# Transformer block with attention and mLSTM, then two memory-attention layers, gated FFNs

A Trainium2 kernel in Tile, and a series of changes to it. Each change is traced through the code, then its result is given.

The kernel keeps 256 rows as two residual tiles `h[0]` and `h[1]` and runs a first mixing block, five gated FFNs and two further mixing layers over them. Weight pieces stream through `raw` buffers, are split into high and low float32r parts by the scalar and vector engines, and each linear layer accumulates three products per block in a PSUM bank. The `Order` object is a build-time clock: `mm` and `flip` advance `side.now`, and `side.run` resumes spawned generator tasks, so it fixes the order in which instructions are traced. `boundary` spawns a task that transposes a residual tile and applies gains for the next layer, and `lin` calls `side.until(*ready)` so that this task is traced before its readers. Semaphores and slot waits are then derived from that traced order.

## The inputs

The reference program's inputs, by name, type and shape:

~~~text
x: float32 [1, 256, 1024]
norm_mix_g: float32 [1, 1024]
w_in: float32 [1, 1024, 5640]
conv_w: float32 [1, 4, 1024]
b_igate: float32 [1, 4]
b_fgate: float32 [1, 4]
mlstm_norm_g: float32 [1, 512]
w_proj_a: float32 [1, 512, 1024]
w_proj_b: float32 [1, 512, 1024]
w_out: float32 [1, 1024, 1024]
norm_ffn_g: float32 [1, 1024]
w_gate_up: float32 [1, 1024, 5632]
w_down: float32 [1, 2816, 1024]
norm_final_g: float32 [1024]
mem_2: float32 [1, 256, 1024]
positions_2: int32 [1, 256]
ffn1_norm_2: float32 [2, 1024]
ffn1_w_gate_2: float32 [2, 1024, 2816]
ffn1_w_up_2: float32 [2, 1024, 2816]
ffn1_w_down_2: float32 [2, 2816, 1024]
mix_norm_2: float32 [2, 1024]
mem_norm_2: float32 [2, 1024]
w_in_2: float32 [2, 1024, 2560]
w_mem_kv_2: float32 [2, 1024, 512]
mem_q_norm_2: float32 [2, 64]
mem_k_norm_2: float32 [2, 64]
w_out_2: float32 [2, 1024, 1024]
a_q_norm_2: float32 [1, 64]
a_k_norm_2: float32 [1, 64]
a_rel_bias_2: float32 [1, 12, 257]
b_q_norm_2: float32 [1, 64]
b_k_norm_2: float32 [1, 64]
b_lambda_q1_2: float32 [1, 64]
b_lambda_k1_2: float32 [1, 64]
b_lambda_q2_2: float32 [1, 64]
b_lambda_k2_2: float32 [1, 64]
b_subln_2: float32 [1, 128]
ffn2_norm_2: float32 [2, 1024]
ffn2_w_gate_2: float32 [2, 1024, 2816]
ffn2_w_up_2: float32 [2, 1024, 2816]
ffn2_w_down_2: float32 [2, 2816, 1024]
~~~

## The kernel

This version passes the check below. Parts that the changes do not touch are left out, as marked.

~~~python
import math
from collections import deque
from contextlib import ExitStack
import concourse.bass as bass
import concourse.tile as tile
from concourse import mybir
from concourse._compat import with_exitstack
F32 = mybir.dt.float32
FR = mybir.dt.float32r
BF16 = mybir.dt.bfloat16
I32 = mybir.dt.int32
AF = mybir.ActivationFunctionType
ALU = mybir.AluOpType
AX = mybir.AxisListType
PSUM = bass.MemoryType.PSUM
EPS = 1e-6
LAMBDA_INIT = 0.8 - 0.6 * math.exp(-0.3)
NJ = 11
RAW_BUFS = 3
W_BUFS = 8
C_BUFS = 11
C2_BUFS = 10
SPLIT_AHEAD = 4
LOAD_AHEAD = 2
CRIT = 300
SPLIT_W = 512
C_ID, C_AI = 0, 128
C_INV = 256
C_N = 288
D_TRI, D_ONE, D_COS, D_SIN, D_CAUS, D_MLM, D_CHK = 0, 128, 256, 384, 512, 640, 768
D_N = 896
G_MIX1, G_FFN1B, G_F1, G_MX, G_MEM, G_F2 = 0, 8, 16, 32, 48, 64
G_CONV = 80
G_AQ, G_AK, G_MQ, G_MK, G_SUB = 112, 113, 114, 116, 118
G_FIN = 119
G_N = 127
R_GATE, R_MLG, R_BQ, R_BK, R_LAM, R_FIN = 0, 8, 520, 584, 648, 904
R_N = 1928
class Ready:
    def __init__(self):
        self.at = None
class Order:
    def __init__(self):
        self.now = 0.0
        self.tasks = []
    def ready(self, event, after):
        event.at = self.now + after
    def _due(self, wait):
        if isinstance(wait, float):
            return wait
        at = [e.at for e in wait]
        return math.inf if None in at else max(at, default=0.0)
    def spawn(self, task):
        self.tasks.append([task, self.now])
    def run(self):
        again = True
        while again:
            again = False
            for entry in list(self.tasks):
                if self._due(entry[1]) <= self.now:
                    again = True
                    wait = next(entry[0], None)
                    if wait is None:
                        self.tasks.remove(entry)
                    else:
                        entry[1] = wait if isinstance(wait, list) else self.now + wait
    def tick(self, cost):
        self.now += cost
        self.run()
    def until(self, *events):
        self.run()
        while self._due(events) > self.now:
            nxt = min([self._due(w) for _, w in self.tasks] + [self._due(events)])
            assert nxt < math.inf
            self.now = max(self.now, nxt)
            self.run()
    def finish(self):
        while self.tasks:
            self.now = max(self.now, min(self._due(w) for _, w in self.tasks))
            self.run()
# ... lines 81 to 96 left out
):
# ... lines 98 to 101 left out
    base = ctx.enter_context(tc.tile_pool(name="base", bufs=1))
    sm = ctx.enter_context(tc.tile_pool(name="sm", bufs=4))
    wp = ctx.enter_context(tc.tile_pool(name="wp", bufs=1))
    tmp = ctx.enter_context(tc.tile_pool(name="tmp", bufs=2))
    psg = ctx.enter_context(tc.tile_pool(name="psg", bufs=6, space=PSUM))
    pst = ctx.enter_context(tc.tile_pool(name="pst", bufs=2, space=PSUM))
    def bank():
        return psg.tile([128, 512], F32, tag="g", name="bank")
    def trbank():
        return pst.tile([128, 512], F32, tag="t", name="trbank")
    def mm(out, lhsT, rhs, start, stop):
        pe.matmul(out=out, lhsT=lhsT, rhs=rhs, start=start, stop=stop)
        n = rhs.free_size()
        side.now += n / 2400 if rhs.dtype != F32 else max(n, 128) / 600
    def flip(out, in_, identity=None):
        pe.transpose(out=out, in_=in_, identity=ident if identity is None else identity)
        side.now += 0.11
    def crit():
        return tc.high_priority(offset=CRIT)
    def small(n, name):
        return sm.tile([128, n], F32, tag=f"s{n}", name=name)
    h = [base.tile([128, 1024], F32, name=f"h{t}") for t in range(2)]
    cst = base.tile([128, C_N], F32, name="cst")
    gc = base.tile([128, G_N], F32, name="gc")
    for c in range(2):
        nc.sync.dma_start(out=h[0][:, 512 * c:512 * c + 512], in_=x[0:128, 512 * c:512 * c + 512])
    nc.scalar.dma_start(out=cst, in_=consts)
    nc.scalar.dma_start(out=gc, in_=cols)
    ident = cst[:, C_ID:C_ID + 128]
    anti = cst[:, C_AI:C_AI + 128]
    mhalf = base.tile([128, 16], F32, name="mhalf")
    pool.memset(mhalf, -0.5)
    act.activation(out=small(1, "warm"), in_=mhalf[:, 0:1], func=AF.Square)
    def row_bcast(tile_, lo, n):
        nc.sync.dma_start(out=tile_, in_=rows[0:1, lo:lo + n].to_broadcast([128, n]))
    stream = {"load": 0, "split": 0}
    raws, parts = {}, {}
    NP = weights.shape[0]
    def load_to(n):
        while stream["load"] < min(n, NP):
            i = stream["load"]
            r = wp.tile([128, 2048], F32, tag="raw", bufs=RAW_BUFS, name="raw")
            n_dma = 2 if i == 0 else 1
            for q in range(n_dma):
                w = 2048 // n_dma
                nc.sync.dma_start(out=r[:, w * q:w * q + w], in_=weights[i, :, w * q:w * q + w])
            if i == 1:
                nc.sync.dma_start(out=h[1], in_=x[128:256, :])
            raws[i] = r
            stream["load"] += 1
    def split(hi, lo, src):
        act.copy(out=hi, in_=src)
        dve.tensor_tensor(out=lo, in0=src, in1=hi.bitcast(F32), op=ALU.subtract)
    def split_to(n):
        while stream["split"] < min(n, 2 * NP):
# ... lines 157 to 159 left out
            hi = wp.tile([128, 1024], FR, tag="wh", bufs=W_BUFS, name="wh")
            lo = wp.tile([128, 1024], FR, tag="wl", bufs=W_BUFS, name="wl")
            for s in range(0, 1024, SPLIT_W):
                split(hi[:, s:s + SPLIT_W], lo[:, s:s + SPLIT_W], r[:, 1024 * m + s:1024 * m + s + SPLIT_W])
            parts[i, m] = (hi, lo)
            stream["split"] += 1
    def half(i, m, n):
        split_to(2 * i + m + 1 + SPLIT_AHEAD)
        hi, lo = parts[i, m]
        return hi.rearrange("p (k n) -> p k n", n=n), lo.rearrange("p (k n) -> p k n", n=n)
    def mm3(acc, xh, xl, wh, wl, first, last):
        mm(acc, xh, wh, first, False)
        mm(acc, xh, wl, False, False)
        mm(acc, xl, wh, False, last)
        side.run()
    def lin(u, pieces, k0=0):
        uh, ul, ready = u
        side.until(*ready)
        acc = bank()
        n = len(pieces)
        for a, i in enumerate(pieces):
            for m in range(2):
                wh, wl = half(i, m, 512)
                for kk in range(2):
                    k = k0 + 4 * a + 2 * m + kk
                    mm3(acc, uh[:, k], ul[:, k], wh[:, kk], wl[:, kk],
                        a == 0 and m == 0 and kk == 0, a == n - 1 and m == 1 and kk == 1)
        return acc
    def power(dst, src, n):
        pool.tensor_tensor(out=dst, in0=src, in1=mhalf[:, 0:n], op=ALU.pow)
    def row_rstd(src, prescale=None):
        junk = tmp.tile([128, 1024], F32, tag="sc", bufs=1, name="junk")
        ss = small(1, "ss")
        act.activation(out=junk, in_=src, func=AF.Square, accum_out=ss)
        if prescale is not None:
            dve.tensor_scalar(out=ss, in0=ss, scalar1=prescale, scalar2=prescale, op0=ALU.mult, op1=ALU.mult)
        ms = small(1, "ms")
        dve.tensor_scalar(out=ms, in0=ss, scalar1=1.0 / 1024, scalar2=EPS, op0=ALU.mult, op1=ALU.add)
        r = sm.tile([128, 1], F32, tag="r", bufs=8, name="r")
        power(r, ms, 1)
        return r
    def scaled(src, by, by2=None):
        o = sm.tile([128, 1], F32, tag="rs", bufs=12, name="rs")
        if by2 is None:
            dve.tensor_scalar(out=o, in0=src, scalar1=by, scalar2=None, op0=ALU.mult)
        else:
            dve.tensor_scalar(out=o, in0=src, scalar1=by, scalar2=by2, op0=ALU.mult, op1=ALU.mult)
        return o
    def new_u(t, tag="u"):
        uh = base.tile([128, 8, 128], FR, tag=f"{tag}h{t}", name="uh")
        ul = base.tile([128, 8, 128], FR, tag=f"{tag}l{t}", name="ul")
        return uh, ul, []
    def put_T(u, k0, n, src, gains=None, gain1=None, keep=None):
        uh, ul, _ = u
        b = trbank()
        for i in range(n):
            flip(b[:, 128 * i:128 * i + 128], src[:, 128 * i:128 * i + 128])
        b3 = b.rearrange("p (k n) -> p k n", n=128)[:, 0:n]
        hi, lo = uh[:, k0:k0 + n], ul[:, k0:k0 + n]
        if gains is not None:
            s = tmp.tile([128, 4, 128], F32, tag="uf", name="uf") if keep is None else keep[:, k0:k0 + n]
            dve.tensor_tensor(out=s, in0=b3, op=ALU.mult,
                              in1=gains.unsqueeze(2).to_broadcast([128, n, 128]))
            split(hi, lo, s)
        elif gain1 is not None:
            act.activation(out=hi, in_=b3, func=AF.Copy, scale=gain1)
            dve.scalar_tensor_tensor(out=lo, in0=b3, scalar=gain1, in1=hi.bitcast(F32),
                                     op0=ALU.mult, op1=ALU.subtract)
        else:
            split(hi, lo, b3)
    def boundary(t, src, gains, wait=1.4, keep=None, after=None):
        u = new_u(t)
        ev = Ready()
        u[2].append(ev)
        def task():
            yield wait
            with crit():
                for c in range(2):
                    put_T(u, 4 * c, 4, src[:, 512 * c:512 * c + 512], gains=gains[:, 4 * c:4 * c + 4], keep=keep)
            side.ready(ev, 2.4)
            if after is not None:
                after()
        side.spawn(task())
        return u
    def gcol(lo):
        return gc[:, lo:lo + 8]
    def ffn(*args):
        with tc.tile_pool(name=f"ffn{args[0]}", bufs=2, reuse_waits="tile") as fp:
            ffn_body(fp, *args)
    def ffn_body(fp, p0, u, r, res_scale, finish, during=None):
        rh, r2 = [None, None], [None, None]
        accd = [None, None]
        hidT, hid_ready = {}, {}
        def gup(j):
            return (p0, p0 + 1) if j == 0 else (p0 + 3 * j - 1, p0 + 3 * j)
        def dnp(j):
            return p0 + (3 * j + 4 if j < NJ - 1 else 32)
        def gu(t, j):
            acc = lin(u[t], gup(j))
            ev = Ready()
            if j == 0:
                with crit():
                    rh[t], r2[t] = scaled(r[t], 0.5), scaled(r[t], r[t], 0.5)
            def task():
                with crit():
                    th = fp.tile([128, 256], F32, tag="th", name="th")
                    act.activation(out=th, in_=acc[:, 0:256], func=AF.Tanh, scale=rh[t])
                    dve.scalar_tensor_tensor(out=th, in0=th, scalar=1.0, in1=acc[:, 0:256], op0=ALU.add, op1=ALU.mult)
                    hd = fp.tile([128, 256], F32, tag="hid", name="hid")
                    dve.scalar_tensor_tensor(out=hd, in0=acc[:, 256:512], scalar=r2[t], in1=th, op0=ALU.mult, op1=ALU.mult)
                yield 1.8
                hh = fp.tile([128, 2, 128], FR, tag=f"hh{t}", name="hh")
                hl = fp.tile([128, 2, 128], FR, tag=f"hl{t}", name="hl")
                b = trbank()
                for i in range(2):
                    flip(b[:, 128 * i:128 * i + 128], hd[:, 128 * i:128 * i + 128])
                with crit():
                    split(hh, hl, b[:, 0:256].rearrange("p (k n) -> p k n", n=128))
                hidT[t, j] = hh, hl
                side.ready(ev, 1.3)
            hid_ready[t, j] = ev
            side.spawn(task())
            side.run()
        def dn(t, j, kts=(0, 1)):
            if accd[t] is None:
                accd[t] = [bank(), bank()]
            side.until(hid_ready[t, j])
            hh, hl = hidT[t, j]
            order = [(c, k) for c in range(2) for k in kts] if j == NJ - 1 else [(c, k) for k in kts for c in range(2)]
            for c, k in order:
                wh, wl = half(dnp(j), k, 512)
                mm3(accd[t][c], hh[:, k], hl[:, k], wh[:, c], wl[:, c], j == 0 and k == 0, j == NJ - 1 and k == 1)
        def fin(t):
            for c in range(2):
                sl = h[t][:, 512 * c:512 * c + 512]
                with crit():
                    dve.scalar_tensor_tensor(out=sl, in0=accd[t][c], scalar=res_scale, in1=sl, op0=ALU.mult, op1=ALU.add)
            finish(t)
        for j in range(NJ - 1):
            gu(0, j)
            if j:
                dn(0, j - 1)
            gu(1, j)
            if j:
                dn(1, j - 1)
            if during and j == 5:
                during()
        j = NJ - 1
# ... lines 308 to 316 left out
    def scores(mix, qT, kT, t, n, add, st):
        p = mix.tile([128, 2, 2, 256], F32, tag="p", bufs=2, name="p")
        sums = sm.tile([128, 2, 2], F32, tag="sums", name="sums")
        sb = [bank().rearrange("p (j n) -> p j n", j=2)[:, :, 0:n] for _ in range(2)]
        for j in range(2):
            for a in range(2):
                lo = 64 * a
                mm(sb[a][:, j], lhsT=qT[lo:lo + 64, j, 128 * t:128 * t + 128], rhs=kT[lo:lo + 64, j, 0:n],
                   start=True, stop=add is None)
            if add is not None:
                for a in range(2):
                    lhs, rhs, c0 = add
                    rr = rhs[2 * j + a] if isinstance(rhs, list) else rhs
                    mm(sb[a][:, j, c0:c0 + rr.shape[-1]], lhsT=lhs, rhs=rr, start=False, stop=True)
        for a in range(2):
            s = sb[a]
            nm = small(2, "nm")
            dve.tensor_reduce(out=nm, in_=s, axis=AX.X, op=ALU.max, negate=True)
            for j in range(2):
                act.activation(out=p[:, j, a, 0:n], in_=s[:, j], func=AF.Exp, bias=nm[:, j:j + 1],
                               accum_out=sums[:, j, a:a + 1])
        rs = sm.tile([128, 2, 2], F32, tag="rsum", bufs=10, name="rs")
        dve.reciprocal(out=rs, in_=sums)
# ... lines 340 to 355 left out
    def heads_out(u, k0, st, v):
        b = bank()
        nb = st["n"] // 128
        for a in range(4):
            lo, j = 64 * (a % 2), a // 2
            for kb in range(nb):
                mm(b[lo:lo + 64, 128 * j:128 * j + 128], lhsT=v(kb, a), rhs=st["pt"][:, a * nb + kb],
                   start=kb == 0, stop=kb == nb - 1)
        split(u[0][:, k0:k0 + 2], u[1][:, k0:k0 + 2], b[:, 0:256].rearrange("p (k n) -> p k n", n=128))
    def first_mix(p0):
        with tc.tile_pool(name="mix1", bufs=1, reuse_waits="tile") as mix:
            def big(name, shape=(128, 1024), dt=F32):
                return mix.tile(list(shape), dt, tag="c", bufs=C_BUFS, name=name)
            wg = mix.tile([128, 8, 8], F32, name="wg")
            nc.sync.dma_start(out=wg, in_=w_gates)
            gbias = mix.tile([128, 8], F32, name="gbias")
            row_bcast(gbias, R_GATE, 8)
            identb = mix.tile([128, 128], BF16, name="identb")
            caus = mix.tile([128, 128], BF16, name="caus")
            mlm = mix.tile([128, 128], BF16, name="mlm")
            c1 = mix.tile([128, 512], F32, name="c1")
            mlg = mix.tile([128, 512], F32, name="mlg")
            oh = mix.tile([128, 4, 128], F32, name="oh")
            def constants():
                nc.sync.dma_start(out=c1, in_=consts1[:, 0:512])
                masks = big("masks", (128, 256))
                nc.sync.dma_start(out=masks, in_=consts1[:, D_CAUS:D_CAUS + 256])
                row_bcast(mlg, R_MLG, 512)
                dve.tensor_copy(out=identb, in_=ident)
                dve.tensor_copy(out=caus, in_=masks[:, 0:128])
                dve.tensor_copy(out=mlm, in_=masks[:, 128:256])
                for i in range(4):
                    dve.tensor_copy(out=oh[0:4, i], in_=ident[0:4, i:i + 1].to_broadcast([4, 128]))
            def chain(*parts):
                for f, wait in parts:
                    f()
                    yield wait
            u, r, rh = [], [], []
            gT = mix.tile([128, 256], F32, tag="th", bufs=2, name="gT")
            gz = mix.tile([128, 2, 8], F32, name="gz")
            uf = []
            for t in range(2):
                uf.append(big("uf", (128, 8, 128)))
                def rstd(t=t):
                    r.append(row_rstd(h[t]))
                    rh.append(scaled(r[t], 0.5))
                u.append(boundary(t, h[t], gcol(G_MIX1), 0.0 if t == 0 else 4.0, uf[t], after=rstd))
            def gate_mm():
                for t in range(2):
                    gb = bank()
                    for k in range(8):
                        mm(gb[0:8, 0:128], wg[:, k], uf[t][:, k], k == 0, k == 7)
                    dve.tensor_copy(out=gT[0:8, 128 * t:128 * t + 128], in_=gb[0:8, 0:128])
            def gates0():
                b = trbank()
                for t in range(2):
                    flip(b[:, 8 * t:8 * t + 8], gT[0:8, 128 * t:128 * t + 128], ident[0:8, 0:8])
                for t in range(2):
                    dve.scalar_tensor_tensor(out=gz[:, t], in0=b[:, 8 * t:8 * t + 8], scalar=r[t], in1=gbias,
                                             op0=ALU.mult, op1=ALU.add)
            def g48(name):
                return mix.tile([128, 2, 4], F32, name=name)
# ... lines 418 to 420 left out
            Mrow = mix.tile([128, 256], F32, name="Mrow")
            arow = mix.tile([128, 256], F32, tag="th", bufs=2, name="arow")
            def gates1():
                dve.scalar_tensor_tensor(out=af, in0=fg, scalar=-1.0, in1=fg, op0=ALU.mult, op1=ALU.max)
                act.activation(out=e1, in_=af, func=AF.Exp, scale=-1.0)
                dve.tensor_scalar(out=s1, in0=e1, scalar1=2.0, scalar2=None, op0=ALU.add)
                dve.reciprocal(out=s1, in_=s1)
                dve.tensor_tensor(out=s1, in0=s1, in1=e1, op=ALU.mult)
                dve.tensor_tensor(out=s2, in0=s1, in1=s1, op=ALU.mult)
                dve.tensor_scalar(out=pp, in0=s2, scalar1=1.0 / 19, scalar2=None, op0=ALU.mult)
                for k in (17, 15, 13, 11, 9, 7, 5, 3):
                    dve.scalar_tensor_tensor(out=pp, in0=pp, scalar=1.0 / k, in1=s2, op0=ALU.add, op1=ALU.mult)
                dve.scalar_tensor_tensor(out=pp, in0=pp, scalar=1.0, in1=s1, op0=ALU.add, op1=ALU.mult)
                dve.tensor_scalar(out=pp, in0=pp, scalar1=2.0, scalar2=None, op0=ALU.mult)
                dve.scalar_tensor_tensor(out=logf, in0=fg, scalar=0.0, in1=pp, op0=ALU.min, op1=ALU.subtract)
            def gates2():
                b = bank()
                tri, one = c1[:, D_TRI:D_TRI + 128], c1[:, D_ONE:D_ONE + 128]
                mm(b[:, 0:4], tri, logf[:, 0], True, True)
                mm(b[:, 4:8], tri, logf[:, 1], True, False)
                mm(b[:, 4:8], one, logf[:, 0], False, True)
                b3 = b[:, 0:8].rearrange("p (t n) -> p t n", t=2)
                dve.tensor_copy(out=Ft, in_=b3)
                dve.tensor_tensor(out=at, in0=ig, in1=Ft, op=ALU.subtract)
            def gates3():
                b = trbank()
                for t in range(2):
                    flip(b[0:4, 128 * t:128 * t + 128], at[:, t])
                dve.tensor_copy(out=arow[0:4], in_=b[0:4, 0:256])
                dve.tensor_tensor_scan(out=Mrow[0:4], data0=arow[0:4], data1=arow[0:4], initial=0.0,
                                       op0=ALU.max, op1=ALU.max)
# ... lines 452 to 467 left out
            def conv(w, bl):
# ... lines 469 to 476 left out
                th = mix.tile([128, 256], F32, tag="th", bufs=2, name="th")
# ... lines 478 to 481 left out
            def ml_scores(hd):
# ... lines 483 to 490 left out
                e = mix.tile([128, 512], F32, tag="p", bufs=2, name="e")
                act.activation(out=e[:, 0:256], in_=eb[:, 0:256], func=AF.Exp, scale=-1.0, bias=at[:, 0, hd:hd + 1])
                act.activation(out=e[:, 256:384], in_=eb[:, 256:384], func=AF.Exp, scale=-1.0, bias=at[:, 1, hd:hd + 1])
                pt = mix.tile([128, 384], F32, tag="mpt", bufs=2, name="pt")
# ... lines 495 to 497 left out
            def ml_out(hd):
                if nd[0] is None:
                    nd[0] = big("nd", (128, 2, 4, 130))
                pt = ml.pop(hd)
# ... lines 502 to 507 left out
            def ml_norm(t):
                if yb[0] is None:
                    yb[0] = big("yb", (128, 2, 512))
                num = nd[0][:, t, :, 0:128]
                den = nd[0][:, t, :, 128]
                rd, ms = small(4, "rd"), small(4, "ms4")
                dve.scalar_tensor_tensor(out=rd, in0=den, scalar=-1.0, in1=den, op0=ALU.mult, op1=ALU.max)
                dve.tensor_tensor(out=rd, in0=rd, in1=emt[:, t], op=ALU.max)
                dve.reciprocal(out=rd, in_=rd)
                y = yb[0][:, t].rearrange("p (a n) -> p a n", a=4)
                act.activation(out=y, in_=num, func=AF.Square)
                dve.tensor_reduce(out=ms, in_=y, axis=AX.X, op=ALU.add)
                dve.tensor_tensor(out=ms, in0=ms, in1=rd, op=ALU.mult)
                dve.tensor_tensor(out=ms, in0=ms, in1=rd, op=ALU.mult)
                dve.tensor_scalar(out=ms, in0=ms, scalar1=1.0 / 128, scalar2=EPS, op0=ALU.mult, op1=ALU.add)
                fac = small(4, "fac4")
                power(fac, ms, 4)
                dve.scalar_tensor_tensor(out=fac, in0=fac, scalar=0.5, in1=rd, op0=ALU.mult, op1=ALU.mult)
                dve.tensor_tensor(out=y, in0=num, in1=fac.unsqueeze(2).to_broadcast([128, 4, 128]), op=ALU.mult)
                dve.tensor_tensor(out=yb[0][:, t], in0=yb[0][:, t], in1=gob[0][:, t], op=ALU.mult)
            def recurrence():
                yield u[0][2] + u[1][2]
                gate_mm()
                yield 2.0
                constants()
                gates0()
                yield 0.5
                gates1()
                yield 4.0
                gates2()
                yield 1.2
                gates3()
                yield 1.8
                gates4()
                for hd in range(5):
                    if hd < 4:
                        yield [gates_ready, cv_ready[0, hd], cv_ready[1, hd]]
                        ml_scores(hd)
                        yield 2.6
                    if hd == 0:
                        yield V1_ready
                    if hd:
                        ml_out(hd - 1)
                for t in range(2):
                    yield [gob_ready[t]]
                    ml_norm(t)
                    yield 6.0
                    put_T(yT[t], 4, 4, yb[0][:, t])
                    side.ready(y_ready[t][2], 1.5)
# ... lines 557 to 564 left out
            def at_scores(c, t):
                st = stq[c, t] = {}
                scores(mix, qT[0][:, 2 * c:2 * c + 2], kT[0][:, 2 * c:2 * c + 2], t, 128 * (t + 1),
                       (identb, caus, 128 * t), st)
                normalise(st)
            def at_T(c, t):
                st = stq[c, t]
                st["pt"] = mix.tile([128, 8, 128], F32, tag="pt", bufs=1, name="pt")
                probs_T(st["pt"], st["p"].rearrange("p j a n -> p (j a) n"), st["n"])
            def at_out(c, t):
                heads_out(yT[t], 2 * c, stq.pop((c, t)),
                          lambda kb, a: va[0][:, kb, 256 * c + 64 * a:256 * c + 64 * a + 64])
                side.ready(y_ready[t][c], 1.6)
# ... lines 578 to 589 left out
            side.spawn(attention())
            def flip4(src):
                b = trbank()
                for i in range(4):
                    flip(b[:, 128 * i:128 * i + 128], src[:, 128 * i:128 * i + 128])
                return b.rearrange("p (k n) -> p k n", n=128)
            def ev_conv(w):
                zr = [Ready(), Ready()]
                def convs():
                    yield zr
                    for bl in range(4):
                        conv(w, bl)
                        yield 2.6
                side.spawn(convs())
                def f(t, acc):
                    z = tmp.tile([128, 512], F32, tag="z", name="z")
# ... lines 606 to 608 left out
                    def task():
                        yield 1.5
                        act.copy(out=zT[w][:, :, 3 + 128 * t:131 + 128 * t], in_=flip4(z))
                        side.ready(zr[t], 0.5)
# ... lines 613 to 619 left out
            def ev_rope(w, dst, scale):
                def f(t, acc):
                    if dst[0] is None:
                        dst[0] = big("qkT", (128, 4, 256))
                    z = tmp.tile([128, 8, 64], F32, tag="z", name="z")
                    z2 = tmp.tile([128, 8, 64], F32, tag="sc", bufs=1, name="z2")
# ... lines 626 to 635 left out
                    def task():
                        yield 4.5
                        act.activation(out=dst[0][:, :, 128 * t:128 * t + 128], in_=flip4(z.rearrange("p a n -> p (a n)")),
                                       func=AF.Copy, scale=scale)
                        side.ready(qk_ready[w][t], 1.5)
# ... lines 641 to 656 left out
                def f(t, acc):
                    if t == 0:
                        tg[c] = big("tg", (128, 2, 512))
                    act.activation(out=tg[c][:, t], in_=acc, func=AF.Tanh, scale=rh[t])
# ... lines 661 to 669 left out
            for c in range(2):
                for t in range(2):
# ... lines 672 to 675 left out
                    z = tmp.tile([128, 512], F32, tag="z", name="z")
# ... lines 677 to 679 left out
                    mT[t][2].append(ev)
                    def task(t=t, c=c, sl=sl, ev=ev):
                        yield 2.6
                        put_T(mT[t], 4 * c, 4, m[t][:, sl])
                        side.ready(ev, 1.6)
# ... lines 685 to 697 left out
    rope2 = base.tile([128, 2, 2, 2, 64], F32, name="rope2")
    lam = base.tile([128, 1], F32, name="lam")
    gqk = base.tile([128, 3], F32, name="gqk")
    subg = base.tile([128, 1], F32, name="subg")
    def second_params():
# ... lines 703 to 707 left out
        with tc.tile_pool(name="prm", bufs=1) as prm:
            gr = prm.tile([128, 384], F32, name="gr")
            row_bcast(gr, R_BQ, 384)
            pi = prm.tile([128, 2], I32, name="pi")
            nc.scalar.dma_start(out=pi, in_=positions.rearrange("o (t p) -> p (o t)", p=128),
                                allow_slow_non_contiguous=True)
            pf = prm.tile([128, 2], F32, name="pf")
            dve.tensor_copy(out=pf, in_=pi)
            lp = prm.tile([128, 2, 64], F32, name="lp")
            l4 = gr[:, 128:384].rearrange("p (a b n) -> p a b n", a=2, b=2)
            dve.tensor_tensor(out=lp, in0=l4[:, :, 0], in1=l4[:, :, 1], op=ALU.mult)
            ls = prm.tile([128, 2], F32, name="ls")
# ... lines 720 to 723 left out
            ang = prm.tile([128, 2, 32], F32, name="ang")
# ... lines 725 to 727 left out
            trig = prm.tile([128, 2, 2, 32], F32, name="trig")
            nt = prm.tile([128, 2, 32], F32, name="nt")
            MAGIC = 12582912.0
            PI = 3.1415925
# ... lines 732 to 757 left out
    def head_norm(z, n, w=64):
        v = z[:, 0:n]
        sc = tmp.tile([128, 1024], F32, tag="sc", bufs=1, name="sq")
# ... lines 761 to 768 left out
    def second_mix(layer, p0, u, r):
        mix = mixes[layer]
        def big(name, shape=(128, 1024), dt=F32):
            return mix.tile(list(shape), dt, tag="c", bufs=C2_BUFS, name=name)
        if layer == 1:
            identb = mix.tile([128, 128], BF16, name="identb")
            chk = mix.tile([128, 128], BF16, name="chk")
            c1 = mix.tile([128, 128], F32, name="chkf")
# ... lines 777 to 786 left out
        def load_T(c):
            Tb[c] = big("Tb", (128, 4, 256))
            src = bass.AP(rel.tensor, rel.offset + 4 * c * 384, [[1, 128], [384, 4], [1, 256]])
            nc.sync.dma_start(out=Tb[c], in_=src)
            pool.memset(Tb[c][64:128, :, 192:256], -1e30)
        def get_o(t):
            if o[t] is None:
                o[t] = big("o", (128, 768))
            return o[t]
        def get_oT(t):
            if oT[t] is None:
                oT[t] = big("oh", (128, 8, 128), FR), big("ol", (128, 8, 128), FR), o_ready[t]
            return oT[t]
# ... lines 800 to 805 left out
        def ev_qk(c):
            def f(t, acc):
# ... lines 808 to 811 left out
                z = tmp.tile([128, 8, 64], F32, tag="z", name="z")
                act.activation(out=z, in_=acc.rearrange("p (a n) -> p a n", n=64), func=AF.Copy, scale=r[t])
                head_norm(z, 8)
                if layer == 1:
                    z2 = tmp.tile([128, 8, 64], F32, tag="sc", bufs=1, name="z2")
# ... lines 817 to 825 left out
                def task():
                    yield 9.0 if layer else 6.0
                    b3 = flipped(z, 4)
                    dst = qk[c][:, :, 128 * t:128 * t + 128]
                    if layer == 0:
                        act.activation(out=dst[:, 0:2], in_=b3[:, 0:2], func=AF.Copy, scale=gqk[:, 0:1])
                        act.copy(out=dst[:, 2:4], in_=b3[:, 2:4])
                    else:
                        act.copy(out=dst, in_=b3)
                    side.ready(qk_ready[c][t], 1.8)
# ... lines 836 to 856 left out
        def at_T(c, t):
# ... lines 858 to 860 left out
            st["pt"] = mix.tile([128, nb, 128], F32, tag=f"pt{nb}", bufs=3, name="pt")
            p_ = st["p"]
            probs_T(st["pt"], p_.rearrange("p j a n -> p (j a) n") if layer == 0 else p_[:, :, 0], st["n"])
        def vslice(kb, lo, n):
            if lo < 512:
                return vt[0][:, kb, lo:lo + n]
            return vt[1][:, kb, lo - 512:lo - 512 + n]
        def at_out(c, t):
# ... lines 869 to 872 left out
            else:
# ... lines 874 to 880 left out
                act.copy(out=ot, in_=b[:, 0:256])
        def subln(t, lo, n):
            head_norm(get_o(t)[:, 128 * lo:128 * (lo + n)].rearrange("p (a n) -> p a n", n=128), n, 128)
            yield 4.0
# ... lines 885 to 887 left out
        def mem_scores(t):
            st = stq["m", t] = {}
            scores(mix, qm[0], km["kT"], t, 256, None, st)
            normalise(st)
        def mem_T(t):
            st = stq["m", t]
            st["pt"] = mix.tile([128, 8, 128], F32, tag="pt8", bufs=3 if layer == 0 else 2, name="pt")
            probs_T(st["pt"], st["p"].rearrange("p j a n -> p (j a) n"), 256)
        def mem_out(t):
            heads_out(get_oT(t), 6, stq.pop(("m", t)), lambda kb, a: km["v"][:, kb, 64 * a:64 * a + 64])
            side.ready(o_ready[t][3], 1.6)
        def ev_v1qm(t, acc):
# ... lines 900 to 904 left out
            z = tmp.tile([128, 8, 64], F32, tag="z", name="z")
            act.activation(out=z[:, 0:4], in_=acc[:, 256:512].rearrange("p (a n) -> p a n", n=64), func=AF.Copy, scale=r[t])
            head_norm(z, 4)
            def task():
                yield 5.0
                act.activation(out=qm[0][:, :, 128 * t:128 * t + 128], in_=flipped(z, 2), func=AF.Copy,
                               scale=gqk[:, 1 + layer:2 + layer])
                side.ready(qm_ready[t], 1.2)
            side.spawn(task())
        def ev_v0(t, acc):
            if t == 0:
                vt[0] = big("v0", (128, 2, 512))
            act.activation(out=vt[0][:, t], in_=acc, func=AF.Copy, scale=r[t])
            side.ready(v_ready[0][t], 1.3)
# ... lines 919 to 924 left out
            def task():
                if c == "m":
                    yield [mine, qm_ready[t]]
                    mem_scores(t)
                else:
                    yield [mine] + qk_ready[c][0:t + 1]
                    at_scores(c, t)
                side.ready(nxt_, 2.6 if t or c == "m" else 1.6)
                yield 5.0 if t or c == "m" else 4.0
                (mem_T if c == "m" else at_T)(*((t,) if c == "m" else (c, t)))
                ev = pt_ready[c, t] = Ready()
                side.ready(ev, 1.5)
                yield [ev]
                if c == "m":
                    mem_out(t)
                elif c == 2:
                    yield v_ready[1][0:t + 1]
                    at_out(c, t)
                    if layer == 1:
                        yield 1.0
                        yield from subln(t, 4, 2)
# ... lines 946 to 980 left out
    def memory_prep(layer, mp):
        d = mems[layer] = {"u": [], "r": []}
        for t in range(2):
            ms = mp.tile([128, 1024], F32, tag="mem", bufs=2, name="mem")
            nc.scalar.dma_start(out=ms, in_=mem[128 * t:128 * t + 128, :])
            ev = Ready()
            u = mp.tile([128, 8, 128], FR, name=f"mh{t}"), mp.tile([128, 8, 128], FR, name=f"ml{t}"), [ev]
            def task(u=u, ms=ms, ev=ev, t=t):
                yield 6.0 + 12.0 * t
                for c in range(2):
                    put_T(u, 4 * c, 4, ms[:, 512 * c:512 * c + 512],
                          gains=gcol(G_MEM + 8 * layer)[:, 4 * c:4 * c + 4])
                    yield 2.0
                side.ready(ev, 1.5)
            side.spawn(task())
            d["u"].append(u)
            d["r"].append(row_rstd(ms))
    km = {"kT": base.tile([128, 2, 256], F32, name="kmT"), "v": base.tile([128, 2, 256], F32, name="vm")}
    def memory_kv(layer, p0):
        d = mems[layer]
        for t in range(2):
            acc = lin(d["u"][t], (p0, p0 + 1))
            act.activation(out=km["v"][:, t], in_=acc[:, 256:512], func=AF.Copy, scale=d["r"][t])
            z = tmp.tile([128, 8, 64], F32, tag="z", name="z")
            act.activation(out=z[:, 0:4], in_=acc[:, 0:256].rearrange("p (a n) -> p a n", n=64), func=AF.Copy, scale=d["r"][t])
            head_norm(z, 4)
            def task(z=z, t=t):
                yield 5.0
                zf = z.rearrange("p a n -> p (a n)")
                b = trbank()
                for i in range(2):
                    flip(b[:, 128 * i:128 * i + 128], zf[:, 128 * i:128 * i + 128])
                act.copy(out=km["kT"][:, :, 128 * t:128 * t + 128], in_=b[:, 0:256].rearrange("p (k n) -> p k n", n=128))
            side.spawn(task())
    P_FFN = 3 * NJ
# ... lines 1016 to 1020 left out
    p += 30
    nxt = {"u": [None, None], "r": [None, None]}
    with tc.tile_pool(name="fin", bufs=1) as fin:
        gf = fin.tile([128, 1024], F32, name="gf")
        row_bcast(gf, R_FIN, 1024)
        gfin = fin.tile([128, 8], F32, name="gfin")
        dve.tensor_tensor(out=gfin, in0=gcol(G_FIN), in1=gcol(G_F1), op=ALU.mult)
        def finish_first(t):
            nxt["r"][t] = sm.tile([128, 1], F32, tag="r", bufs=8, name="r")
            def residual():
                with crit():
                    rf = row_rstd(h[t])
                    dve.tensor_tensor(out=h[t], in0=h[t], in1=gf, op=ALU.mult)
                    r2 = row_rstd(h[t], prescale=rf)
                    dve.tensor_tensor(out=nxt["r"][t], in0=rf, in1=r2, op=ALU.mult)
                act.activation(out=h[t], in_=h[t], func=AF.Copy, scale=rf)
            nxt["u"][t] = boundary(t, h[t], gfin, after=residual)
        ffn(p, u, r, 1.0, finish_first, second_params)
    if probe:
        probe("block1", h)
    p += P_FFN
    def finish_into(g0):
        def f(t):
            nxt["u"][t] = boundary(t, h[t], gcol(g0))
            nxt["r"][t] = row_rstd(h[t])
        return f
    def finish_last(t):
        nc.sync.dma_start(out=out[128 * t:128 * t + 128, :], in_=h[t])
    for layer in range(2):
        with tc.tile_pool(name=f"memp{layer}", bufs=1, reuse_waits="tile") as mp:
            ffn(p, list(nxt["u"]), list(nxt["r"]), 0.5, finish_into(G_MX + 8 * layer),
                lambda: memory_prep(layer, mp))
            if probe:
# ... lines 1054 to 1056 left out
        with tc.tile_pool(name=f"mix2_{layer}", bufs=1, reuse_waits="tile") as mixp:
            mixes[layer] = mixp
            u, r = second_mix(layer, p, nxt["u"], nxt["r"])
        if probe:
            probe(f"mix2_{layer}", h)
        p += 16
        ffn(p, u, r, 0.5, finish_into(G_F1 + 8) if layer == 0 else finish_last)
        p += P_FFN
    side.finish()
    assert p == NP
def _layout(inputs):
    import numpy as np
    A = {k: np.asarray(v) for k, v in inputs.items()}
    f32 = np.float32
    def kxn(w, cols):
        w = w[:, cols]
        k = w.shape[0] // 512
        return list(w.reshape(k, 4, 128, 512).transpose(0, 2, 1, 3).reshape(k, 128, 2048))
    def ffn(wg, wu, wd):
        gu = []
        for j in range(NJ):
            s = slice(256 * j, 256 * j + 256)
            gu.append(kxn(np.concatenate([wg[:, s], wu[:, s]], axis=1), slice(None)))
        dn = [wd[256 * j:256 * j + 256].reshape(2, 128, 1024).transpose(1, 0, 2).reshape(128, 2048) for j in range(NJ)]
        o = gu[0] + gu[1]
        for j in range(NJ - 2):
            o += [dn[j]] + gu[j + 2]
        return o + [dn[NJ - 2], dn[NJ - 1]]
# ... lines 1085 to 1093 left out
    F = A["w_gate_up"].shape[2] // 2
    pieces += ffn(A["w_gate_up"][0][:, :F], A["w_gate_up"][0][:, F:], A["w_down"][0])
    for l in range(2):
# ... lines 1097 to 1099 left out
        for c in range(3):
            pieces += kxn(np.concatenate([w[:, 256 * c:256 * c + 256], w[:, 768 + 256 * c:1024 + 256 * c]], axis=1),
                          slice(None))
        pieces += kxn(w, slice(2048, 2560)) + kxn(w, slice(1536, 2048))
        for c in range(2):
            pieces += kxn(A["w_out_2"][l], slice(512 * c, 512 * c + 512))
        pieces += ffn(A["ffn2_w_gate_2"][l], A["ffn2_w_up_2"][l], A["ffn2_w_down_2"][l])
    weights = np.stack(pieces)
    w_gates = np.ascontiguousarray(w_in[:, 3584:3592].reshape(8, 128, 8).transpose(1, 0, 2))
    i = np.arange(128)
    consts = np.zeros((128, C_N), f32)
    consts[:, C_ID:C_ID + 128] = np.eye(128)
    consts[:, C_AI:C_AI + 128] = np.eye(128)[::-1]
    consts[:, C_INV:C_INV + 32] = f32(1.0) / np.power(f32(10000.0), np.arange(0, 64, 2, dtype=f32) / f32(64))
    consts1 = np.zeros((128, D_N), f32)
    consts1[:, D_TRI:D_TRI + 128] = i[:, None] <= i[None, :]
    consts1[:, D_ONE:D_ONE + 128] = 1.0
    consts1[:, D_CAUS:D_CAUS + 128] = np.where(i[None, :] > i[:, None], -1e30, 0.0)
    consts1[:, D_MLM:D_MLM + 128] = np.where(i[:, None] > i[None, :], 1e30, 0.0)
    consts1[:, D_CHK:D_CHK + 128] = np.where((i[:, None] < 64) & (i[None, :] >= 64), -1e30, 0.0)
    inv = np.power(f32(10000.0), -np.arange(32, dtype=f32) / f32(32)).astype(f32)
    ang = (np.arange(256, dtype=f32)[:, None] * inv[None, :]).astype(np.float64)
    cos = np.cos(ang).astype(f32).reshape(2, 128, 32)
    sin = np.sin(ang).astype(f32).reshape(2, 128, 32)
    for t in range(2):
        consts1[:, D_COS + 64 * t:D_COS + 64 * t + 64] = np.concatenate([cos[t], cos[t]], axis=1)
        consts1[:, D_SIN + 64 * t:D_SIN + 64 * t + 64] = np.concatenate([-sin[t], sin[t]], axis=1)
    def col(v):
        return v.reshape(-1, 128).T
    def twice(v):
        return np.concatenate([v, v])[:, None]
    conv = A["conv_w"][0].reshape(4, 8, 128).transpose(2, 1, 0).reshape(128, 32)
    cols = np.concatenate(
        [col(A["norm_mix_g"][0]), col(A["norm_ffn_g"][0])]
        + [col(A[n][l]) for n in ("ffn1_norm_2", "mix_norm_2", "mem_norm_2", "ffn2_norm_2") for l in range(2)]
        + [conv, twice(A["a_q_norm_2"][0]), twice(A["a_k_norm_2"][0])]
        + [twice(A["mem_q_norm_2"][l]) for l in range(2)] + [twice(A["mem_k_norm_2"][l]) for l in range(2)]
        + [A["b_subln_2"][0][:, None], col(A["norm_final_g"])], axis=1)
    rows = np.concatenate(
        [A["b_igate"][0], A["b_fgate"][0], A["mlstm_norm_g"][0], A["b_q_norm_2"][0], A["b_k_norm_2"][0],
         A["b_lambda_q1_2"][0], A["b_lambda_k1_2"][0], A["b_lambda_q2_2"][0], A["b_lambda_k2_2"][0],
         A["norm_final_g"]])[None, :]
    rb = A["a_rel_bias_2"][0]
    rel = np.concatenate([np.repeat(rb[:, 256:257], 127, axis=1), rb[:, ::-1]], axis=1)
    return {
        "x": A["x"][0], "mem": A["mem_2"][0], "positions": A["positions_2"], "weights": weights, "w_gates": w_gates,
        "consts": consts, "consts1": consts1, "cols": cols, "rows": rows, "rel": rel,
    }
def kernel(**inputs):
    import numpy as _np
    import concourse.bacc as _bacc
# ... lines 1151 to 1155 left out
    for name, a in _layout(inputs).items():
        a = _np.ascontiguousarray(a)
        arrays[f"in_{name}_dram"] = a
        args.append(nc.dram_tensor(f"in_{name}_dram", a.shape, _mybir.dt.from_np(a.dtype), kind="ExternalInput").ap())
    out = nc.dram_tensor("out_0_dram", (256, 1024), _mybir.dt.from_np(_np.dtype("float32")), kind="ExternalOutput").ap()
    with _tile.TileContext(nc) as tc:
        kernel_body(tc, *args, out)
    r = _run(nc, [arrays], core_ids=[0])
    return _np.asarray(r.results[0]["out_0_dram"]).reshape(1, 256, 1024)
~~~

## The check

Each version is built for the chip and then run in the instruction-level simulator with its race detector on. The run must end, and the outputs must be finite and agree with the reference within bounds. A version can fail by a data race (a PSUM bank conflict among them), a semaphore race, a deadlock, NaN or inf, wrong values, a read of memory that it has not written, or a refusal by the build. The simulator fills memory that was never written with NaN and refuses most reads of bytes that still belong to an earlier tile. Tile gives a tile its slot at its first write; tiles of one tag take their slots in the order in which the code first writes them, while other ready work may be reordered; a deadlock over slots is found when the kernel is built.

## Change 1, to the kernel above

This one passes the check and is taken as given; some later changes start from it.

~~~diff
--- before.py
+++ after.py
@@ -131,9 +131,8 @@
     anti = cst[:, C_AI:C_AI + 128]
     mhalf = base.tile([128, 16], F32, name="mhalf")
     pool.memset(mhalf, -0.5)
-    act.activation(out=small(1, "warm"), in_=mhalf[:, 0:1], func=AF.Square)
     def row_bcast(tile_, lo, n):
-        nc.sync.dma_start(out=tile_, in_=rows[0:1, lo:lo + n].to_broadcast([128, n]))
+        nc.scalar.dma_start(out=tile_, in_=rows[0:1, lo:lo + n].to_broadcast([128, n]))
     stream = {"load": 0, "split": 0}
     raws, parts = {}, {}
     NP = weights.shape[0]
@@ -145,7 +144,7 @@
             for q in range(n_dma):
                 w = 2048 // n_dma
                 nc.sync.dma_start(out=r[:, w * q:w * q + w], in_=weights[i, :, w * q:w * q + w])
-            if i == 1:
+            if i == 0:
                 nc.sync.dma_start(out=h[1], in_=x[128:256, :])
             raws[i] = r
             stream["load"] += 1
@@ -258,8 +257,7 @@
             acc = lin(u[t], gup(j))
             ev = Ready()
             if j == 0:
-                with crit():
-                    rh[t], r2[t] = scaled(r[t], 0.5), scaled(r[t], r[t], 0.5)
+                rh[t], r2[t] = scaled(r[t], 0.5), scaled(r[t], r[t], 0.5)
             def task():
                 with crit():
                     th = fp.tile([128, 256], F32, tag="th", name="th")
@@ -367,7 +365,7 @@
             def big(name, shape=(128, 1024), dt=F32):
                 return mix.tile(list(shape), dt, tag="c", bufs=C_BUFS, name=name)
             wg = mix.tile([128, 8, 8], F32, name="wg")
-            nc.sync.dma_start(out=wg, in_=w_gates)
+            nc.scalar.dma_start(out=wg, in_=w_gates)
             gbias = mix.tile([128, 8], F32, name="gbias")
             row_bcast(gbias, R_GATE, 8)
             identb = mix.tile([128, 128], BF16, name="identb")
@@ -377,9 +375,9 @@
             mlg = mix.tile([128, 512], F32, name="mlg")
             oh = mix.tile([128, 4, 128], F32, name="oh")
             def constants():
-                nc.sync.dma_start(out=c1, in_=consts1[:, 0:512])
+                nc.scalar.dma_start(out=c1, in_=consts1[:, 0:512])
                 masks = big("masks", (128, 256))
-                nc.sync.dma_start(out=masks, in_=consts1[:, D_CAUS:D_CAUS + 256])
+                nc.scalar.dma_start(out=masks, in_=consts1[:, D_CAUS:D_CAUS + 256])
                 row_bcast(mlg, R_MLG, 512)
                 dve.tensor_copy(out=identb, in_=ident)
                 dve.tensor_copy(out=caus, in_=masks[:, 0:128])
@@ -396,10 +394,10 @@
             uf = []
             for t in range(2):
                 uf.append(big("uf", (128, 8, 128)))
-                def rstd(t=t):
-                    r.append(row_rstd(h[t]))
-                    rh.append(scaled(r[t], 0.5))
-                u.append(boundary(t, h[t], gcol(G_MIX1), 0.0 if t == 0 else 4.0, uf[t], after=rstd))
+                u.append(boundary(t, h[t], gcol(G_MIX1), 0.0 if t == 0 else 4.0, uf[t]))
+            for t in range(2):
+                r.append(row_rstd(h[t]))
+                rh.append(scaled(r[t], 0.5))
             def gate_mm():
                 for t in range(2):
                     gb = bank()
@@ -1033,7 +1031,7 @@
                     dve.tensor_tensor(out=h[t], in0=h[t], in1=gf, op=ALU.mult)
                     r2 = row_rstd(h[t], prescale=rf)
                     dve.tensor_tensor(out=nxt["r"][t], in0=rf, in1=r2, op=ALU.mult)
-                act.activation(out=h[t], in_=h[t], func=AF.Copy, scale=rf)
+                dve.tensor_scalar(out=h[t], in0=h[t], scalar1=rf, scalar2=None, op0=ALU.mult)
             nxt["u"][t] = boundary(t, h[t], gfin, after=residual)
         ffn(p, u, r, 1.0, finish_first, second_params)
     if probe:
~~~

## Change 2, on top of change 1

~~~diff
--- before.py
+++ after.py
@@ -189,9 +189,8 @@
     def row_rstd(src, prescale=None):
         junk = tmp.tile([128, 1024], F32, tag="sc", bufs=1, name="junk")
         ss = small(1, "ss")
-        act.activation(out=junk, in_=src, func=AF.Square, accum_out=ss)
-        if prescale is not None:
-            dve.tensor_scalar(out=ss, in0=ss, scalar1=prescale, scalar2=prescale, op0=ALU.mult, op1=ALU.mult)
+        act.activation(out=junk, in_=src, func=AF.Square, accum_out=ss,
+                       scale=1.0 if prescale is None else prescale)
         ms = small(1, "ms")
         dve.tensor_scalar(out=ms, in0=ss, scalar1=1.0 / 1024, scalar2=EPS, op0=ALU.mult, op1=ALU.add)
         r = sm.tile([128, 1], F32, tag="r", bufs=8, name="r")
@@ -246,7 +245,8 @@
         with tc.tile_pool(name=f"ffn{args[0]}", bufs=2, reuse_waits="tile") as fp:
             ffn_body(fp, *args)
     def ffn_body(fp, p0, u, r, res_scale, finish, during=None):
-        rh, r2 = [None, None], [None, None]
+        rh = [scaled(r[t], 0.5) for t in range(2)]
+        r2 = [scaled(r[t], r[t], 0.5) for t in range(2)]
         accd = [None, None]
         hidT, hid_ready = {}, {}
         def gup(j):
@@ -256,8 +256,6 @@
         def gu(t, j):
             acc = lin(u[t], gup(j))
             ev = Ready()
-            if j == 0:
-                rh[t], r2[t] = scaled(r[t], 0.5), scaled(r[t], r[t], 0.5)
             def task():
                 with crit():
                     th = fp.tile([128, 256], F32, tag="th", name="th")
@@ -394,7 +392,11 @@
             uf = []
             for t in range(2):
                 uf.append(big("uf", (128, 8, 128)))
-                u.append(boundary(t, h[t], gcol(G_MIX1), 0.0 if t == 0 else 4.0, uf[t]))
+                u.append(boundary(t, h[t], gcol(G_MIX1), 0.1, uf[t]))
+                side.until()
+                if t == 0:
+                    side.until(*u[0][2])
+            side.until(*u[1][2])
             for t in range(2):
                 r.append(row_rstd(h[t]))
                 rh.append(scaled(r[t], 0.5))
@@ -524,7 +526,6 @@
                 dve.tensor_tensor(out=y, in0=num, in1=fac.unsqueeze(2).to_broadcast([128, 4, 128]), op=ALU.mult)
                 dve.tensor_tensor(out=yb[0][:, t], in0=yb[0][:, t], in1=gob[0][:, t], op=ALU.mult)
             def recurrence():
-                yield u[0][2] + u[1][2]
                 gate_mm()
                 yield 2.0
                 constants()
@@ -1026,11 +1027,10 @@
         def finish_first(t):
             nxt["r"][t] = sm.tile([128, 1], F32, tag="r", bufs=8, name="r")
             def residual():
-                with crit():
-                    rf = row_rstd(h[t])
-                    dve.tensor_tensor(out=h[t], in0=h[t], in1=gf, op=ALU.mult)
-                    r2 = row_rstd(h[t], prescale=rf)
-                    dve.tensor_tensor(out=nxt["r"][t], in0=rf, in1=r2, op=ALU.mult)
+                rf = row_rstd(h[t])
+                dve.tensor_tensor(out=h[t], in0=h[t], in1=gf, op=ALU.mult)
+                r2 = row_rstd(h[t], prescale=rf)
+                dve.tensor_tensor(out=nxt["r"][t], in0=rf, in1=r2, op=ALU.mult)
                 dve.tensor_scalar(out=h[t], in0=h[t], scalar1=rf, scalar2=None, op0=ALU.mult)
             nxt["u"][t] = boundary(t, h[t], gfin, after=residual)
         ffn(p, u, r, 1.0, finish_first, second_params)
~~~

The change folds `prescale` into the `Square` activation, computes `rh` and `r2` at the start of `ffn_body`, waits for both boundaries inside `first_mix`, and drops `crit()` from `residual`. Two things are to be checked: whether `uf` is written before `gate_mm` reads it without the first yield of `recurrence`, and whether each `r[t]` is written before `scaled` reads it at the start of `ffn_body`.

`boundary` puts its `put_T` calls in a spawned task. `side.until(*u[0][2])` and `side.until(*u[1][2])` advance `side.now` past the 0.1 wait until each `ev` is due. Each task calls `put_T` for `c` 0 and 1 with `keep`, so all 8 blocks of both `uf` tiles are traced above `def recurrence`. `gate_mm` reads written tiles.

`finish_first` creates `nxt["r"][t]` with `sm.tile`, and its write is the `tensor_tensor` with `in0=rf, in1=r2` in `residual`. That function runs as `after` in a task behind `yield wait` of 1.4, and `fin` ends at `finish(t)`, which only spawns the task. The next `ffn` call receives `list(nxt["r"])`, and `ffn_body` now opens with `rh = [scaled(r[t], 0.5) for t in range(2)]`.

The line that drives the task is `side.until(*ready)` in `lin`, reached later through `gu`. For the `t` that `fin` handled last, the read is traced before the write. It meets one of the 8 slots of tag `r` while the bytes still belong to an earlier tile from `row_rstd`.

Verdict: it reads memory that it has not written, or goes out of bounds.

Result: the version read memory that it had not written, or went out of bounds.

~~~text
RuntimeError: Attempt to read data for sbuf tensor r_3691 (id: 600) accessed memory that's potentially conflicting with
  - r_166 (line 196, id: 44)
~~~

## Change 3, to the kernel above

~~~diff
--- before.py
+++ after.py
@@ -267,7 +267,7 @@
                     dve.scalar_tensor_tensor(out=th, in0=th, scalar=1.0, in1=acc[:, 0:256], op0=ALU.add, op1=ALU.mult)
                     hd = fp.tile([128, 256], F32, tag="hid", name="hid")
                     dve.scalar_tensor_tensor(out=hd, in0=acc[:, 256:512], scalar=r2[t], in1=th, op0=ALU.mult, op1=ALU.mult)
-                yield 1.8
+                yield 4.0
                 hh = fp.tile([128, 2, 128], FR, tag=f"hh{t}", name="hh")
                 hl = fp.tile([128, 2, 128], FR, tag=f"hl{t}", name="hl")
                 b = trbank()
@@ -399,7 +399,7 @@
                 def rstd(t=t):
                     r.append(row_rstd(h[t]))
                     rh.append(scaled(r[t], 0.5))
-                u.append(boundary(t, h[t], gcol(G_MIX1), 0.0 if t == 0 else 4.0, uf[t], after=rstd))
+                u.append(boundary(t, h[t], gcol(G_MIX1), 0.0 if t == 0 else 6.0, uf[t], after=rstd))
             def gate_mm():
                 for t in range(2):
                     gb = bank()
@@ -533,7 +533,7 @@
                 gates0()
                 yield 0.5
                 gates1()
-                yield 4.0
+                yield 8.5
                 gates2()
                 yield 1.2
                 gates3()
@@ -1109,7 +1109,6 @@
     i = np.arange(128)
     consts = np.zeros((128, C_N), f32)
     consts[:, C_ID:C_ID + 128] = np.eye(128)
-    consts[:, C_AI:C_AI + 128] = np.eye(128)[::-1]
     consts[:, C_INV:C_INV + 32] = f32(1.0) / np.power(f32(10000.0), np.arange(0, 64, 2, dtype=f32) / f32(64))
     consts1 = np.zeros((128, D_N), f32)
     consts1[:, D_TRI:D_TRI + 128] = i[:, None] <= i[None, :]
@@ -1141,6 +1140,7 @@
          A["norm_final_g"]])[None, :]
     rb = A["a_rel_bias_2"][0]
     rel = np.concatenate([np.repeat(rb[:, 256:257], 127, axis=1), rb[:, ::-1]], axis=1)
+    rel = np.stack([rel[:, 127 - p:383 - p] for p in range(128)])
     return {
         "x": A["x"][0], "mem": A["mem_2"][0], "positions": A["positions_2"], "weights": weights, "w_gates": w_gates,
         "consts": consts, "consts1": consts1, "cols": cols, "rows": rows, "rel": rel,
~~~

The change lengthens three waits, leaves the `C_AI` block of `consts` at zero, and passes `rel` as a stack of 128 shifted windows. Two things are to be checked: whether the access pattern in `load_T` picks the intended bias elements from `rel` in its new layout, and whether every result that depends on `anti` is right with that block zero.

`load_T` reads from offset `4 * c * 384` with `[[1, 128], [384, 4], [1, 256]]`: partition p, head i and element e take flat index 384·(4c + i) + p + e. That suits one row of 384 elements per head. The added `np.stack` makes `rel` 128 windows with 256 elements per head, while the access pattern is unchanged. At c = 0, i = 2, p = e = 0 the index is 768 = 3 · 256, the start of head 3 where head 2 is meant. Partitions also start one element apart instead of one window apart, so `Tb` holds wrong bias elements.

`anti` is the view `cst[:, C_AI:C_AI + 128]`, and `cst` is filled from `consts`. Without the reversed `np.eye(128)`, `np.zeros` leaves that block zero, and a matrix product with `anti` as an operand is zero.

A bias that goes through it vanishes, together with the -1e30 that `pool.memset` writes into `Tb[c]`. A bias that does not carries the wrong elements. Either way the scores lack the model's bias, and the outputs are wrong.

Verdict: it gives wrong values.

Result: the version gave wrong values.

~~~text
output 0 (1, 256, 1024): relative error 9.286e-01 (under 2e-2 is asked for); farthest at (0, 56, 881): 66.07228088378906 for -128.1765899658203
~~~

## Change 4, on top of change 1

~~~diff
--- before.py
+++ after.py
@@ -189,9 +189,8 @@
     def row_rstd(src, prescale=None):
         junk = tmp.tile([128, 1024], F32, tag="sc", bufs=1, name="junk")
         ss = small(1, "ss")
-        act.activation(out=junk, in_=src, func=AF.Square, accum_out=ss)
-        if prescale is not None:
-            dve.tensor_scalar(out=ss, in0=ss, scalar1=prescale, scalar2=prescale, op0=ALU.mult, op1=ALU.mult)
+        act.activation(out=junk, in_=src, func=AF.Square, accum_out=ss,
+                       scale=1.0 if prescale is None else prescale)
         ms = small(1, "ms")
         dve.tensor_scalar(out=ms, in0=ss, scalar1=1.0 / 1024, scalar2=EPS, op0=ALU.mult, op1=ALU.add)
         r = sm.tile([128, 1], F32, tag="r", bufs=8, name="r")
@@ -394,7 +393,11 @@
             uf = []
             for t in range(2):
                 uf.append(big("uf", (128, 8, 128)))
-                u.append(boundary(t, h[t], gcol(G_MIX1), 0.0 if t == 0 else 4.0, uf[t]))
+                u.append(boundary(t, h[t], gcol(G_MIX1), 0.1, uf[t]))
+                side.until()
+                if t == 0:
+                    side.until(*u[0][2])
+            side.until(*u[1][2])
             for t in range(2):
                 r.append(row_rstd(h[t]))
                 rh.append(scaled(r[t], 0.5))
@@ -524,7 +527,6 @@
                 dve.tensor_tensor(out=y, in0=num, in1=fac.unsqueeze(2).to_broadcast([128, 4, 128]), op=ALU.mult)
                 dve.tensor_tensor(out=yb[0][:, t], in0=yb[0][:, t], in1=gob[0][:, t], op=ALU.mult)
             def recurrence():
-                yield u[0][2] + u[1][2]
                 gate_mm()
                 yield 2.0
                 constants()
@@ -1024,15 +1026,13 @@
         gfin = fin.tile([128, 8], F32, name="gfin")
         dve.tensor_tensor(out=gfin, in0=gcol(G_FIN), in1=gcol(G_F1), op=ALU.mult)
         def finish_first(t):
+            rf = row_rstd(h[t])
+            nxt["u"][t] = boundary(t, h[t], gfin)
+            dve.tensor_tensor(out=h[t], in0=h[t], in1=gf, op=ALU.mult)
+            r2 = row_rstd(h[t], prescale=rf)
             nxt["r"][t] = sm.tile([128, 1], F32, tag="r", bufs=8, name="r")
-            def residual():
-                with crit():
-                    rf = row_rstd(h[t])
-                    dve.tensor_tensor(out=h[t], in0=h[t], in1=gf, op=ALU.mult)
-                    r2 = row_rstd(h[t], prescale=rf)
-                    dve.tensor_tensor(out=nxt["r"][t], in0=rf, in1=r2, op=ALU.mult)
-                dve.tensor_scalar(out=h[t], in0=h[t], scalar1=rf, scalar2=None, op0=ALU.mult)
-            nxt["u"][t] = boundary(t, h[t], gfin, after=residual)
+            dve.tensor_tensor(out=nxt["r"][t], in0=rf, in1=r2, op=ALU.mult)
+            dve.tensor_scalar(out=h[t], in0=h[t], scalar1=rf, scalar2=None, op0=ALU.mult)
         ffn(p, u, r, 1.0, finish_first, second_params)
     if probe:
         probe("block1", h)
~~~

The change folds `prescale` into the `Square` activation, waits for both boundaries inside `first_mix`, and moves the work of `residual` into the body of `finish_first`. Two things are to be checked: whether the task that `boundary` spawns in `finish_first` reads `h[t]` with the values that `gfin` and `nxt["r"][t]` assume, and whether `uf` is written before `gate_mm` reads it.

`boundary` returns right after `side.spawn(task())`, and its task begins with `yield wait` of 1.4. Nothing in `finish_first` calls `side.run`. The multiplications of `h[t]` by `gf` and by `rf` are therefore traced first, and the task's `flip` calls read `h[t]` after both.

`put_T` multiplies what it reads by `gfin`, which is `G_FIN` times `G_F1`, and the next `ffn` scales by `nxt["r"][t]`, which is rf·r2. Since `r2` is computed from rf·h·gf, the intended product is h·gf·gF1·rf·r2, with `h` as it stood before the two multiplications. The task reads h·gf·rf instead, so the product gains a second gf per column and a second rf per row. The next `ffn` takes wrong inputs, though every read is of written memory.

In `first_mix`, `side.until(*u[0][2])` and `side.until(*u[1][2])` run both tasks, and their `put_T` calls write blocks 0–3 and 4–7 of each `uf` before `recurrence` is defined. That place holds. The outputs are finite and wrong.

Verdict: it gives wrong values.

Result: the version gave wrong values.

~~~text
output 0 (1, 256, 1024): relative error 1.400e+00 (under 2e-2 is asked for); farthest at (0, 211, 787): 104.61661529541016 for -150.7783203125
~~~

## Change 5, on top of change 1

This one passes the check and is taken as given; later changes start from it.

~~~diff
--- before.py
+++ after.py
@@ -189,9 +189,8 @@
     def row_rstd(src, prescale=None):
         junk = tmp.tile([128, 1024], F32, tag="sc", bufs=1, name="junk")
         ss = small(1, "ss")
-        act.activation(out=junk, in_=src, func=AF.Square, accum_out=ss)
-        if prescale is not None:
-            dve.tensor_scalar(out=ss, in0=ss, scalar1=prescale, scalar2=prescale, op0=ALU.mult, op1=ALU.mult)
+        act.activation(out=junk, in_=src, func=AF.Square, accum_out=ss,
+                       scale=1.0 if prescale is None else prescale)
         ms = small(1, "ms")
         dve.tensor_scalar(out=ms, in0=ss, scalar1=1.0 / 1024, scalar2=EPS, op0=ALU.mult, op1=ALU.add)
         r = sm.tile([128, 1], F32, tag="r", bufs=8, name="r")
@@ -394,7 +393,11 @@
             uf = []
             for t in range(2):
                 uf.append(big("uf", (128, 8, 128)))
-                u.append(boundary(t, h[t], gcol(G_MIX1), 0.0 if t == 0 else 4.0, uf[t]))
+                u.append(boundary(t, h[t], gcol(G_MIX1), 0.1, uf[t]))
+                side.until()
+                if t == 0:
+                    side.until(*u[0][2])
+            side.until(*u[1][2])
             for t in range(2):
                 r.append(row_rstd(h[t]))
                 rh.append(scaled(r[t], 0.5))
@@ -524,7 +527,6 @@
                 dve.tensor_tensor(out=y, in0=num, in1=fac.unsqueeze(2).to_broadcast([128, 4, 128]), op=ALU.mult)
                 dve.tensor_tensor(out=yb[0][:, t], in0=yb[0][:, t], in1=gob[0][:, t], op=ALU.mult)
             def recurrence():
-                yield u[0][2] + u[1][2]
                 gate_mm()
                 yield 2.0
                 constants()
@@ -1026,11 +1028,10 @@
         def finish_first(t):
             nxt["r"][t] = sm.tile([128, 1], F32, tag="r", bufs=8, name="r")
             def residual():
-                with crit():
-                    rf = row_rstd(h[t])
-                    dve.tensor_tensor(out=h[t], in0=h[t], in1=gf, op=ALU.mult)
-                    r2 = row_rstd(h[t], prescale=rf)
-                    dve.tensor_tensor(out=nxt["r"][t], in0=rf, in1=r2, op=ALU.mult)
+                rf = row_rstd(h[t])
+                dve.tensor_tensor(out=h[t], in0=h[t], in1=gf, op=ALU.mult)
+                r2 = row_rstd(h[t], prescale=rf)
+                dve.tensor_tensor(out=nxt["r"][t], in0=rf, in1=r2, op=ALU.mult)
                 dve.tensor_scalar(out=h[t], in0=h[t], scalar1=rf, scalar2=None, op0=ALU.mult)
             nxt["u"][t] = boundary(t, h[t], gfin, after=residual)
         ffn(p, u, r, 1.0, finish_first, second_params)
~~~

## Change 6, on top of change 5

~~~diff
--- before.py
+++ after.py
@@ -264,7 +264,7 @@
                     dve.scalar_tensor_tensor(out=th, in0=th, scalar=1.0, in1=acc[:, 0:256], op0=ALU.add, op1=ALU.mult)
                     hd = fp.tile([128, 256], F32, tag="hid", name="hid")
                     dve.scalar_tensor_tensor(out=hd, in0=acc[:, 256:512], scalar=r2[t], in1=th, op0=ALU.mult, op1=ALU.mult)
-                yield 1.8
+                yield 4.0
                 hh = fp.tile([128, 2, 128], FR, tag=f"hh{t}", name="hh")
                 hl = fp.tile([128, 2, 128], FR, tag=f"hl{t}", name="hl")
                 b = trbank()
@@ -287,11 +287,17 @@
                 wh, wl = half(dnp(j), k, 512)
                 mm3(accd[t][c], hh[:, k], hl[:, k], wh[:, c], wl[:, c], j == 0 and k == 0, j == NJ - 1 and k == 1)
         def fin(t):
-            for c in range(2):
-                sl = h[t][:, 512 * c:512 * c + 512]
+            last = finish is None
+            w = 256 if last and t else 512
+            for lo in range(0, 1024, w):
+                sl = h[t][:, lo:lo + w]
                 with crit():
-                    dve.scalar_tensor_tensor(out=sl, in0=accd[t][c], scalar=res_scale, in1=sl, op0=ALU.mult, op1=ALU.add)
-            finish(t)
+                    dve.scalar_tensor_tensor(out=sl, in0=accd[t][lo // 512][:, lo % 512:lo % 512 + w], scalar=res_scale,
+                                             in1=sl, op0=ALU.mult, op1=ALU.add)
+                if last:
+                    nc.sync.dma_start(out=out[128 * t:128 * t + 128, lo:lo + w], in_=sl)
+            if not last:
+                finish(t)
         for j in range(NJ - 1):
             gu(0, j)
             if j:
~~~

The change lengthens the wait before the `hd` transposes to 4.0 and gives `fin` a branch for `finish is None` that stores `out` slice by slice. Two things are to be checked: whether each `hd` is transposed before a later `hd` needs its slot, and whether the `finish` that the last `ffn` call passes leads `fin` to store all of `out` after its final update.

Tag `hid` has 2 slots, and each `gu` task writes one `hd` in its first step. Every `gu` begins with `lin` over 2 pieces, 2 halves and 2 blocks: 8 `mm3` calls, 24 matmuls of 512 columns. `mm` adds 512/2400 = 0.213 for each, so one `lin` advances `side.now` by 5.12, with `side.run` after each `mm3`. A task that yields 4.0 is due by the seventh `mm3`, at 4.48. Its two `flip` calls are traced by the end of the following `lin`, before the next `hd` is written, so two slots suffice. `dn` additionally waits with `side.until(hid_ready[t, j])`.

The last `ffn` call passes `finish_last`, a function, so `finish is None` is false in every call. `last` is False, `w` is 512, and `lo` takes 0 and 512. `accd[t][lo // 512][:, 0:512]` is each full bank, once, against the matching half of `h[t]`. The DMA inside the loop is never issued.

`finish(t)` then runs `finish_last`, which stores all 1024 columns of `h[t]` behind both updates. For t = 0 and 1 this covers the 256 rows of `out`.

Verdict: it passes the check.

Result: the version passed the check.

## Change 7, on top of change 5

~~~diff
--- before.py
+++ after.py
@@ -245,7 +245,8 @@
         with tc.tile_pool(name=f"ffn{args[0]}", bufs=2, reuse_waits="tile") as fp:
             ffn_body(fp, *args)
     def ffn_body(fp, p0, u, r, res_scale, finish, during=None):
-        rh, r2 = [None, None], [None, None]
+        rh = [scaled(r[t], 0.5) for t in range(2)]
+        r2 = [scaled(r[t], r[t], 0.5) for t in range(2)]
         accd = [None, None]
         hidT, hid_ready = {}, {}
         def gup(j):
~~~

The change fills `rh` and `r2` by calls to `scaled` at the start of `ffn_body`, and keeps the assignment at `j == 0` in `gu`. Two things are to be checked: whether each `r[t]` has been written when `ffn_body` starts, and whether the twelve slots of tag `rs` hold the added tiles while earlier ones still have readers.

`nxt["r"][t]` is created by `sm.tile` in `finish_first` and written by the last `tensor_tensor` of `residual`. `residual` runs as `after` in the `boundary` task, behind `yield wait` of 1.4, and `fin` ends with `finish(t)`, which only spawns that task. The next `ffn` call takes `list(nxt["r"])`, and `ffn_body` starts with `scaled(r[t], 0.5)`. The `side.until(*ready)` that forces the task is in `lin`, reached here through `gu`. For the `t` that `fin` handled last, the read precedes the write in the trace. The tile has no slot of its own, and the bytes read belong to an earlier tile of tag `r`, which has 8 slots, from `row_rstd`.

Tag `rs` is not at fault: the four added tiles and the four from `gu` make 8 per `ffn`, under 12. The added ones have no reader, because `gu` at `j == 0` replaces `rh[t]` and `r2[t]` before its task uses them.

The values computed from them are unused, but the simulator still refuses this read of bytes that belong to an earlier tile, as it does most such reads.

Verdict: it reads memory that it has not written, or goes out of bounds.

Result: the version read memory that it had not written, or went out of bounds.

~~~text
RuntimeError: Attempt to read data for sbuf tensor r_3699 (id: 604) accessed memory that's potentially conflicting with
  - r_166 (line 196, id: 44)
~~~
